# A change to a kernel

A Trainium2 kernel in raw Bass. Each change is traced through the code before it is run; then its result is given, and at the end why.

## The inputs

From the reference program:

~~~python
D_MODEL = 1024
BATCH = 1
SEQ = 1024
DEPTH = 2
GRID_W = 64
CTX_LEN = 256
D_MIX = D_MODEL
CONV_WIDTH = D_MIX // 4
CONV_KERNEL = 31
ATTN_WIDTH = D_MIX // 2
ATTN_HEAD_DIM = 64
ATTN_HEADS = ATTN_WIDTH // ATTN_HEAD_DIM
ATTN_KV_HEADS = 2
ATTN_GROUP = ATTN_HEADS // ATTN_KV_HEADS
ATTN_WINDOW = 128
ATTN_BLOCK = 128
ROPE_THETA = 10000.0
GLA_WIDTH = D_MIX - CONV_WIDTH - ATTN_WIDTH
GLA_HEADS = 4
GLA_DV = GLA_WIDTH // GLA_HEADS
GLA_DK = GLA_DV // 2
GLA_LOW_RANK = 16
GLA_TAU = 16.0
GLA_CHUNK = 64
NORM_EPS = 1e-6
NEG_INF = -1e30
F32 = jnp.float32
IN_COLUMNS = (
    ('a_val', CONV_WIDTH), ('a_glu', CONV_WIDTH), ('a_gate', CONV_WIDTH),
    ('b_q', ATTN_WIDTH), ('b_k', ATTN_KV_HEADS * ATTN_HEAD_DIM), ('b_v', ATTN_KV_HEADS * ATTN_HEAD_DIM), ('b_gate', ATTN_WIDTH),
    ('c_q', GLA_HEADS * GLA_DK), ('c_k', GLA_HEADS * GLA_DK), ('c_v', GLA_WIDTH),
    ('c_lr_f', GLA_LOW_RANK), ('c_lr_b', GLA_LOW_RANK), ('c_gate', GLA_WIDTH),
)
CHUNK = 64
def setup_inputs(seed=0):
    out = dict(first_inputs(seed))
    for name, value in second_inputs(seed + 1).items():
        if name != "x":
            out[name + "_2"] = value
    return out
def setup_inputs(seed=0):
    import zlib
    import numpy as np
    out = dict(_drawn_inputs(seed))
    spreads = {}
    factors = {'norm1_g_2': 4.268,
     'a_vnorm_g_2': 24.273,
     'a_bs_2': 7.157,
     'b_scale_2': 5.646,
     'c_norm_g_2': 8.0,
     'norm2_g_2': 5.067,
     'conv_b_2': 8.0}
    for name, (base, spread) in spreads.items():
        noise = np.random.default_rng([zlib.crc32(name.encode()), seed]).standard_normal(out[name].shape)
        drawn = base * np.exp(spread * noise) if base else spread * noise
        out[name] = jnp.asarray(drawn.astype(out[name].dtype))
    for name, factor in factors.items():
        out[name] = (out[name] * factor).astype(out[name].dtype)
    return out
~~~

## The kernel

This version passes the check below. Parts that the changes do not touch are left out, as marked.

~~~python
import numpy as np
import concourse.bass as bass
from concourse import mybir
from concourse.alu_op_type import AluOpType as ALU
F32 = mybir.dt.float32
F32R = mybir.dt.float32r
ACT = mybir.ActivationFunctionType
AX = mybir.AxisListType.X
P = 128
D = 1024
DT = D // P
S, C = 1024, 256
# ... lines 13 to 19 left out
HD = 64
# ... lines 21 to 26 left out
IN2 = ["sv0", "sv1", "su0", "su1", "x0", "x1"] + [f"{a}{j}" for j in range(4) for a in "qkvg"]
# ... lines 28 to 56 left out
SEQ = stream()
INDEX = {e[:3]: g for g, e in enumerate(SEQ)}
FIRST_CHUNK = np.cumsum([0] + [len(e[4]) for e in SEQ]).tolist()
def masks():
# ... lines 61 to 95 left out
    at, cols = {}, 0
    for n, a in parts:
        at[n] = (cols, a.shape[1])
        cols += a.shape[1]
    return at, np.concatenate([np.asarray(a, np.float32) for _, a in parts], 1)
# ... lines 101 to 115 left out
def two_mixers(nc, xT, cT, w_mod, w_in1, w_out1, w_up, vec1, vec2, vec3, sinks, gla_up,
               w_in2, w_out2, w_ffn, w_down, a_ws, a_bs, b_w, const, rope1, rope2, out, upto=None, dump=None):
    place = {}
    at = [16512]
# ... lines 120 to 149 left out
    at[0] = body
    h2_hi_ = put("h2_hi", DT * S, F32R)
    h2_lo_ = put("h2_lo", DT * S, F32R)
    h2_hi = h2_hi_[:, :].rearrange("p (j t) -> p j t", t=S)
    h2_lo = h2_lo_[:, :].rearrange("p (j t) -> p j t", t=S)
    work2 = at[0]
    n2 = (229368 - work2) // 4
# ... lines 157 to 159 left out
    wk2 = put("wk2", n2, where=work2)
    gw = put("gw", 2 * DT * T, where=body)
    class Area:
        def __init__(self, tensor, start, end):
            self.t, self.at, self.end = tensor, start, end
        def take(self, n):
            self.at += n
            assert self.at <= self.end, (self.at, self.end)
            return self.t[:, self.at - n:self.at]
    def k(name):
        c, n = CONST_AT[name]
        if name in ("dec", "qdec", "kdec"):
            c -= NC1
            return cst2[:, c:c + n]
        if c > NC1:
            c -= 2048
        return cst[:, c:c + n]
    a = Area(wk1, 0, n1)
    n_t, n_h, n_sq = [a.take(T) for _ in range(2)], [a.take(T) for _ in range(2)], [a.take(T) for _ in range(2)]
# ... lines 179 to 182 left out
    cv_u = [a.take(S + C + 4 * PAD) for _ in range(2)]
    cv_a = [a.take(T) for _ in range(2)]
    a = Area(wk1, 0, n1)
    at_kz = [a.take(T) for _ in range(2)]
# ... lines 187 to 190 left out
    at_s = [a.take(640) for _ in range(2)] + [x[:, 6, 0:640], x[:, 7, 0:640]]
    at_pt = [a.take(640) for _ in range(2)]
# ... lines 193 to 195 left out
    gl_g = [a.take(T) for _ in range(2)]
# ... lines 197 to 206 left out
    gl_x1 = [a.take(512) for _ in range(2)]
    gl_x2 = [a.take(256) for _ in range(2)]
    gl_kz = [a.take(1024) for _ in range(2)]
    gl_a = [a.take(512) for _ in range(2)]
    gl_tmp = a.take(512)
    gl_vz = [a.take(512) for _ in range(2)]
    gl_uz = a.take(512)
    gl_s = [a.take(256) for _ in range(6)]
    gl_dec = a.take(4 * NTT)
    gl_sq, gl_rs = gl_la, gl_e
    a = Area(wk2, 0, n2)
    m_t, m_h, m_sq = [a.take(S) for _ in range(2)], [a.take(S) for _ in range(2)], [a.take(S) for _ in range(2)]
    m_rs = a.take(S)
    xold2 = m_t
    a = Area(wk2, 0, n2)
    sg_v = [a.take(S) for _ in range(2)]
    sg_vz_ = a.take(NBLK * 512)
    sg_vz = sg_vz_.rearrange("p (t h e) -> p t h e", h=4, e=P)
# ... lines 225 to 240 stand in the diff
    a = Area(wk2, 2 * g_n * S, n2)
    ff_up = [a.take(S + 2) for _ in range(4)]
    ff_c = [a.take(S) for _ in range(2)]
    psum = [nc.alloc_psum_tensor(f"bank{i}", [P, 512], F32) for i in range(8)]
    scratch = [nc.dram_tensor(f"residual{i}", [P, DT, S], F32, kind="Internal").ap() for i in range(3)]
    names = """raw_in0 raw_in1 params_in x_in cond_in wm_in0 wm_in1 wm_in2 wm_in3 wm_in4 wm_in5 rope_in up_in
        w_split acc_ready acc_free0 acc_free1 acc_free2
# ... lines 248 to 257 left out
        m_tables sg_ready sg_turned sg_col_ready sg_vz_ready sg_sum sg_mixed po_in po_ready po_sum po_mixed
        re_clear re_cs_in re_raw_ready re_rot re_cos re_roped re_vt re_vt_turned re_v_in re_kt re_kd_ready re_kz_ready
# ... lines 260 to 262 left out
    sem = {n: nc.alloc_semaphore(n) for n in names}
# ... lines 264 to 283 left out
    def proj_index(l, name):
        return INDEX[("in1", l, IN1.index(name))]
    def psum_of(q):
        return psum[q % 3]
    with block:
        @block.sync
        def _(sp):
            def load_weights(g):
                kind, l, i, nk, _ = SEQ[g]
                if g >= 2:
                    sp.wait_ge(sem["w_split"], g - 1)
                src = {"in1": w_in1, "out1": w_out1, "in2": w_in2, "out2": w_out2, "up": w_ffn}.get(kind)
                if kind == "down":
                    grp, d = i
                    f0, f1 = GROUPS[grp]
                    src = w_down[l, d, :, f0 * P:f1 * P]
                else:
                    src = src[l, i]
# ... lines 302 to 307 left out
            def load_old(n, src, width, dst):
                if n >= 2:
                    sp.wait_ge(sem["res_ready"], n - 1)
                sp.dma_start(dst[n % 2][:, 0:width], src).then_inc(sem[f"xold_in{n % 2}"], 16)
# ... lines 312 to 322 left out
            for l in layers:
                for i, name in enumerate(IN1):
# ... lines 325 to 338 left out
                for d in range(DT):
                    load_weights(INDEX[("out1", l, d)])
# ... lines 341 to 351 left out
            if not upto or upto[0] == "two":
                sp.wait_ge(sem["fin_ready"], 8)
                sp.dma_start(scratch[1], x2).then_inc(sem["store1"], 16)
                sp.dma_start(cst2, const[:, NC1:NC1 + 2048]).then_inc(sem["m_tables"], 16)
                for l in layers:
                    for i, name in enumerate(IN2):
                        if name == "sv0":
                            sp.wait_ge(sem["h_ready"], 8 * (3 + 2 * l))
# ... lines 360 to 366 stand in the diff
                        load_weights(INDEX[("in2", l, i)])
                    if upto and upto[1] == l:
                        break
                    sp.wait_ge(sem["lo_ready"], 16 + 8 * (l + 1))
                    if l == 0:
# ... lines 372 to 374 left out
                    for d in range(DT):
                        load_weights(INDEX[("out2", l, d)])
# ... lines 377 to 379 left out
                    for f in range(NF):
                        load_weights(INDEX[("up", l, 2 * f)])
                        load_weights(INDEX[("up", l, 2 * f + 1)])
                        for d in range(DT if f in AFTER else 0):
                            load_weights(INDEX[("down", l, (AFTER[f], d))])
# ... lines 385 to 404 left out
        def _(pe):
            mm = nc.tensor.matmul
            ident = k("ident")
            def project_as_ready(g, hi, lo, ready, before):
                _, _, _, nk, chunks = SEQ[g]
                pe.wait_ge(sem["w_split"], g + 1)
                wh, wl = w_hi[:, (g % 2) * 1024:], w_lo[:, (g % 2) * 1024:]
                for ci in range(len(chunks)):
                    q = FIRST_CHUNK[g] + ci
                    if q >= 3:
                        pe.wait_ge(sem[f"acc_free{q % 3}"], q // 3)
                for kt in range(nk):
                    ws = slice(kt * P, (kt + 1) * P)
                    pe.wait_ge(sem[ready], before + kt + 1)
                    for ci, (t0, n) in enumerate(chunks):
                        o = psum_of(FIRST_CHUNK[g] + ci)[:, 0:n]
                        mm(o, wh[:, ws], hi[:, kt, t0:t0 + n], start=kt == 0, stop=False)
                        mm(o, wh[:, ws], lo[:, kt, t0:t0 + n], start=False, stop=False)
                        last = mm(o, wl[:, ws], hi[:, kt, t0:t0 + n], start=False, stop=kt == nk - 1)
                        if kt == nk - 1:
                            last.then_inc(sem["acc_ready"], 1)
            def project(g, hi, lo, f0=None, only=None):
                _, _, _, nk, chunks = SEQ[g]
                pe.wait_ge(sem["w_split"], g + 1)
                wh, wl = w_hi[:, (g % 2) * 1024:], w_lo[:, (g % 2) * 1024:]
                for ci, (t0, n) in enumerate(chunks):
                    if only is not None and ci != only:
                        continue
                    q = FIRST_CHUNK[g] + ci
                    if q >= 3:
                        pe.wait_ge(sem[f"acc_free{q % 3}"], q // 3)
                    o = psum_of(q)[:, 0:n]
                    for kt in range(nk):
                        ws = slice(kt * P, (kt + 1) * P)
                        at_ = kt if f0 is None else (f0 + kt) % NG
                        mm(o, wh[:, ws], hi[:, at_, t0:t0 + n], start=kt == 0, stop=False)
                        mm(o, wh[:, ws], lo[:, at_, t0:t0 + n], start=False, stop=False)
                        last = mm(o, wl[:, ws], hi[:, at_, t0:t0 + n], start=False, stop=kt == nk - 1)
                    last.then_inc(sem["acc_ready"], 1)
# ... lines 444 to 460 left out
            for l in layers:
# ... lines 462 to 499 left out
                def scores(i):
                    j, n, g = ATT[l][i]
                    lo, hi, _ = near(n)
# ... lines 503 to 510 left out
                def turn(i):
                    j, n, g = ATT[l][i]
                    lo, hi, _ = near(n)
# ... lines 514 to 518 left out
                def weigh(i):
                    j, n, g = ATT[l][i]
                    lo, hi, _ = near(n)
# ... lines 522 to 533 left out
                for j in range(4):
# ... lines 535 to 543 left out
                    for q in range(FIRST_CHUNK[proj_index(l, f"bg{j}") + 1] - 3, FIRST_CHUNK[proj_index(l, f"bg{j}") + 1]):
                        pe.wait_ge(sem[f"acc_free{q % 3}"], q // 3 + 1)
# ... lines 546 to 578 left out
                def sums(n):
# ... lines 580 to 586 left out
                    mm(psum[5][:, 3 * P:4 * P], k("aftb"), la[:, P:2 * P], start=True, stop=True).then_inc(sem["cum_ready"], 1)
# ... lines 588 to 623 left out
                sums(1)
                within(0)
                for n in range(NTT):
                    if n + 2 < NTT:
                        sums(n + 2)
# ... lines 629 to 631 left out
                def update_back(n):
# ... lines 633 to 635 left out
                    for c in range(2):
                        last = mm(psum[3 + n % 2][:, c * 256:(c + 1) * 256], gl_kdz[:, t, c, 1, :], gl_v[:, t, :], start=True, stop=True)
# ... lines 638 to 641 left out
                for n, t in enumerate(BORD):
                    gt = NTT * l + n
                    pe.wait_ge(sem["sb_ready"], gt + 1)
                    if outs or t < NBLK:
                        if n >= 2:
                            pe.wait_ge(sem["obb_added"], outputs(l, n) - 2)
                        for c in (1, 0):
                            for j in range(2):
                                last = mm(psum[5 + n % 2][:, j * P + c * 64:j * P + (c + 1) * 64],
# ... lines 651 to 657 left out
                for j in range(2):
                    for ci, (t0, w) in enumerate(chunks):
                        b, o = [(3, 0), (4, 0), (5, 0)][ci] if j == 0 else [(6, 0), (7, 0), (5, 256)][ci]
                        last = mm(psum[b][:, o:o + w], k("ones64"), gl_sq[:, j * T + t0:j * T + t0 + w], start=True, stop=True)
# ... lines 662 to 664 left out
                project_as_ready(INDEX[("out1", l, 0)], h_hi, h_lo, "lo_ready", 8 * l)
                for d in range(1, DT):
                    project(INDEX[("out1", l, d)], h_hi, h_lo)
# ... lines 668 to 672 left out
            for l in layers:
                nh = 8 * (3 + 2 * l)
                project_as_ready(INDEX[("in2", l, 0)], h2_hi, h2_lo, "h_ready", nh - 8)
                for i in range(1, 6):
                    project(INDEX[("in2", l, i)], h2_hi, h2_lo)
                pe.wait_ge(sem["sg_ready"], 2 * l + 2)
                for t in range(NBLK):
                    for j in range(2):
# ... lines 681 to 686 stand in the diff
                        for h in (2 * j, 2 * j + 1):
# ... lines 688 to 693 stand in the diff
                        pe.wait_ge(sem["sg_mixed"], 2 * (l + 1))
# ... lines 695 to 701 stand in the diff
                    if name[1] != "4":
                        project(INDEX[("in2", l, IN2.index(name))], h2_hi, h2_lo, only=ci)
                def rotate2(r, m):
                    pe.wait_ge(sem["re_raw_ready"], 2 * r + m + 1)
                    for ci in range(2):
                        last = mm(psum[3 + 2 * m + ci][:, :], k("rot"), re_raw[m][:, ci * 512:(ci + 1) * 512], start=True, stop=True)
                    last.then_inc(sem["re_rot"], 1)
                def turn2(b0, src, signal):
                    for t in range(NBLK):
                        last = nc.tensor.transpose(psum[b0 + t // 4][:, (t % 4) * P:(t % 4 + 1) * P], src[:, t * P:(t + 1) * P], ident)
                    last.then_inc(sem[signal], 1)
                def scores2(m):
                    for g in range(2):
                        for n in range(4):
                            sl = slice((4 * (m % 2) + n) * P, (4 * (m % 2) + n + 1) * P)
                            last = mm(psum[3 + g][:, n * P:(n + 1) * P], re_kz[g][:, sl], re_q[:, sl], start=True, stop=True)
                    last.then_inc(sem["re_scores"], 1)
                def output2(m):
# ... lines 720 to 723 left out
                    for n in range(4):
                        b = 4 * (m % 2) + n
                        o = psum[7][:, n * P:(n + 1) * P]
                        mm(o, re_vz[:, b, 0, :], re_a[:, n * P:(n + 1) * P], start=True, stop=False)
                        last = mm(o, re_vz[:, b, 1, :], re_a[:, 512 + n * P:512 + (n + 1) * P], start=False, stop=b == 0)
                        if b:
                            last = mm(o, re_u[:, (b - 1) * P:b * P], re_qd[:, b * P:(b + 1) * P], start=False, stop=True)
                    last.then_inc(sem["re_ysum"], 1)
                def mean2(m):
                    pe.wait_ge(sem["re_ycopied"], m + 1)
                    if m % 2:
                        pe.wait_ge(sem["re_cent"], m)
                    mm(psum[5][:, :], k("ones64"), re_y[:, (m % 2) * 512:(m % 2 + 1) * 512], start=True, stop=True).then_inc(sem["re_mean"], 1)
                def variance2(m):
                    pe.wait_ge(sem["re_sq_ready"], m + 1)
# ... lines 739 to 746 stand in the diff
                        pe.wait_ge(sem["re_am"], 2 * r)
                    rotate2(r, 0)
                    if r:
                        pe.wait_ge(sem["re_cent"], 2 * r)
# ... lines 751 to 757 left out
                    turn2(3, re_raw[0], "re_vt_turned")
# ... lines 759 to 763 left out
                    for t in range(NBLK):
                        last = mm(psum[5 + t // 4][:, (t % 4) * P:(t % 4 + 1) * P], re_kd[:, t * P:(t + 1) * P],
# ... lines 766 to 782 left out
                project_as_ready(INDEX[("out2", l, 0)], h2_hi, h2_lo, "lo_ready", 16 + 8 * l)
                for d in range(1, DT):
                    project(INDEX[("out2", l, d)], h2_hi, h2_lo)
                    add_square(4 + 2 * l, d - 1, CH_LAT, m_sq)
                add_square(4 + 2 * l, DT - 1, CH_LAT, m_sq)
                for f in range(NF):
                    if f == 0:
                        project_as_ready(INDEX[("up", l, 0)], h2_hi, h2_lo, "h_ready", nh)
                    else:
                        project(INDEX[("up", l, 2 * f)], h2_hi, h2_lo)
                    project(INDEX[("up", l, 2 * f + 1)], h2_hi, h2_lo)
                    if f in AFTER:
# ... lines 795 to 797 left out
                        for d in range(DT):
                            project(INDEX[("down", l, (g, d))], g_hi, g_lo, f0)
# ... lines 800 to 803 left out
        def _(act):
            A = nc.scalar.activation
            steps = [0]
            def link(ins):
                steps[0] += 1
                ins.then_inc(sem["act_step"], 1)
                act.wait_ge(sem["act_step"], steps[0])
            def square(n, j, src, sq):
                if j >= 2 or n:
                    act.wait_ge(sem["sq_used"], 8 * n + j - 1 if j >= 2 else 8 * n)
                A(sq[j % 2][:, 0:src.shape[-1]], src, ACT.Square).then_inc(sem["sq_ready"], 1)
# ... lines 815 to 832 left out
            for l in layers:
# ... lines 834 to 839 left out
                def evacuate(g, out_of, func, scale=1.0):
                    for ci, (t0, w) in enumerate(SEQ[g][4]):
                        q = FIRST_CHUNK[g] + ci
                        act.wait_ge(sem["acc_ready"], q + 1)
                        link(A(out_of(t0, w), psum_of(q)[:, 0:w], func, scale=scale))
                        act.sem_inc(sem[f"acc_free{q % 3}"], 1)
                act.wait_ge(sem["h_ready"], 8 * (l + 1))
                for j in range(2):
# ... lines 848 to 850 left out
                    for ci, (t0, w) in enumerate(SEQ[g][4]):
                        q = FIRST_CHUNK[g] + ci
                        act.wait_ge(sem["acc_ready"], q + 1)
                        link(A(cv_sig[:, t0:t0 + w], psum_of(q)[:, 0:w], ACT.Sigmoid))
                        act.sem_inc(sem[f"acc_free{q % 3}"], 1)
                        act.sem_inc(sem["glu_ready"], 1)
                for j in range(2):
                    g = proj_index(l, f"gate{j}")
                    for ci, (t0, w) in enumerate(SEQ[g][4]):
                        q = FIRST_CHUNK[g] + ci
                        act.wait_ge(sem["acc_ready"], q + 1)
                        link(A(x[:, j, t0:t0 + w], psum_of(q)[:, 0:w], ACT.Silu))
                        act.sem_inc(sem[f"acc_free{q % 3}"], 1)
# ... lines 864 to 886 left out
                for b, (t0, t1) in enumerate([(0, 4), (4, 8), (8, 10)]):
                    src = psum[3 + b][:, 0:(t1 - t0) * P].rearrange("p (t e) -> p t e", e=P)
# ... lines 889 to 892 left out
                def copy_context(i):
# ... lines 894 to 897 left out
                    A(at_s[i % 4][:, 0:C], psum[3][:, 0:C], ACT.Copy).then_inc(sem["sca_copied"], 1)
                def exponentials(i):
                    j, n, g = ATT[l][i]
                    s = ATT0[l] + i
                    lo, hi, _ = near(n)
# ... lines 903 to 910 left out
                def copy_turned(i):
                    s = ATT0[l] + i
                    j, n, g = ATT[l][i]
                    lo, hi, _ = near(n)
# ... lines 915 to 959 left out
                for t in range(NTT):
                    act.wait_ge(sem["turned"], NTT * l + t + 1)
                    A(gl_v[:, t, :], psum[3 + t % 5][:, 0:256], ACT.Copy).then_inc(sem["v_copied"], 1)
# ... lines 963 to 978 left out
                for n, t in enumerate(GORD):
                    if n + 2 < NTT:
                        decays(n + 2)
                    if outs or t < NBLK:
                        act.wait_ge(sem["ob_ready"], outputs(l, n))
                        A(x[:, 6:8, t * P:(t + 1) * P], psum[1][:, 0:256].rearrange("p (j t) -> p j t", t=P), ACT.Copy)\
# ... lines 985 to 991 left out
                for j in range(2):
                    for ci, (t0, w) in enumerate(chunks):
# ... lines 994 to 1001 left out
                for j in range(DT):
                    if j >= 6:
                        act.wait_ge(sem["gmix_ready"], 2 * l + j - 5)
                    A(h_hi[:, j, 0:end], x[:, j, 0:end], ACT.Copy).then_inc(sem["hi_ready"], 1)
# ... lines 1006 to 1010 left out
            def evacuate2(g, dst, func, scale=1.0):
                for ci, (t0, w) in enumerate(SEQ[g][4]):
                    q = FIRST_CHUNK[g] + ci
                    act.wait_ge(sem["acc_ready"], q + 1)
                    link(A(dst[:, t0:t0 + w], psum_of(q)[:, 0:w], func, scale=scale))
                    act.sem_inc(sem[f"acc_free{q % 3}"], 1)
            def final(n):
                for j in range(DT):
                    act.wait_ge(sem["t_ready"], 8 * n + j + 1)
                    link(A(x2[:, j], m_t[j % 2], ACT.Copy))
# ... lines 1021 to 1025 left out
            for l in layers:
                w2 = lambda name, i: v2[:, l * NV2 + V2[name] + i:l * NV2 + V2[name] + i + 1]
                norm(3 + 2 * l, m_rs, CH_LAT)
                rounded(3 + 2 * l, 2 + 2 * l, m_t, h2_hi, [(0, S, 0)], lambda j, r: 0.0)
                act.wait_ge(sem["h_ready"], 8 * (3 + 2 * l))
                for j in range(2):
                    evacuate2(INDEX[("in2", l, j)], sg_v[j], ACT.Gelu_apprx_tanh)
                    act.sem_inc(sem["sg_ready"], 1)
                for j in range(2):
                    evacuate2(INDEX[("in2", l, 2 + j)], x2[:, j], ACT.Gelu_apprx_tanh)
# ... lines 1036 to 1045 stand in the diff
                        last = A(x2[:, 2 + j, ci * 512:(ci + 1) * 512], psum[3 + ci][:, :], ACT.Copy, scale=w2("bs", j))
# ... lines 1047 to 1058 stand in the diff
                        act.wait_ge(sem["re_mixed"], m - 1)
                    A(re_y[:, (m % 2) * 512:(m % 2 + 1) * 512], psum[7][:, :], ACT.Copy).then_inc(sem["re_ycopied"], 1)
                def square2(m):
                    act.wait_ge(sem["re_cent"], m + 1)
                    if m:
                        act.wait_ge(sem["re_var"], m)
                    A(re_sq, re_y[:, (m % 2) * 512:(m % 2 + 1) * 512], ACT.Square).then_inc(sem["re_sq_ready"], 1)
                def inverse_deviation(m):
                    act.wait_ge(sem["re_var"], m + 1)
                    if m:
# ... lines 1069 to 1078 stand in the diff
                    act.wait_ge(sem["re_cos"], 2 * r + 1)
                    take(f"v{j}", 0, re_raw[0])
                    take(f"v{j}", 1, re_raw[0])
                    act.sem_inc(sem["re_vt"], 1)
                    take(f"g{j}", 0, x2[:, 4 + j], ACT.Silu)
                    act.wait_ge(sem["re_vt_turned"], r + 1)
                    act.wait_ge(sem["re_clear"], l + 1)
                    for b in range(2):
                        src = psum[3 + b][:, :].rearrange("p (t e) -> p t e", e=P)
                        A(re_v[:, b * 512:(b + 1) * 512], psum[3 + b][:, :], ACT.Copy)
                        for g in range(2):
                            last = A(re_vz[:, 4 * b:4 * b + 4, g, g * HD:(g + 1) * HD], src[:, :, g * HD:(g + 1) * HD], ACT.Copy)
                    last.then_inc(sem["re_v_in"], 1)
                    take(f"g{j}", 1, x2[:, 4 + j], ACT.Silu)
                    if j < 3:
                        take(f"q{j + 1}", 0, re_raw[0])
                    copy_output(2 * r)
                    if j < 3:
                        take(f"q{j + 1}", 1, re_raw[0])
                        act.sem_inc(sem["re_raw_ready"], 1)
                    copy_output(2 * r + 1)
                    square2(2 * r)
                    if j < 3:
                        act.wait_ge(sem["re_rot"], 2 * r + 2)
                        act.wait_ge(sem["re_cos"], 2 * r + 2)
                        take(f"k{j + 1}", 0, re_raw[1])
                    inverse_deviation(2 * r)
                    square2(2 * r + 1)
                    if j < 3:
                        take(f"k{j + 1}", 1, re_raw[1])
                        act.sem_inc(sem["re_raw_ready"], 1)
# ... lines 1110 to 1113 left out
                for j in range(DT):
                    A(h2_hi[:, j], x2[:, j], ACT.Copy).then_inc(sem["hi_ready"], 1)
# ... lines 1116 to 1119 left out
                rounded(4 + 2 * l, 3 + 2 * l, m_t, h2_hi, [(0, S, 0)], lambda j, r: 0.0)
                act.wait_ge(sem["h_ready"], 8 * (4 + 2 * l))
                act.wait_ge(sem["ff_pads"], l + 1)
                def up(f):
# ... lines 1124 to 1126 left out
                    for m in range(2):
                        evacuate2(INDEX[("up", l, 2 * f + m)], ff_up[2 * (f % 2) + m][:, 2:], ACT.Copy)
                    act.sem_inc(sem["ff_up_ready"], 1)
                for f in range(NF):
# ... lines 1131 to 1135 left out
                    A(g_hi[:, f % NG], ff_c[1], ACT.Copy).then_inc(sem["ff_hi"], 1)
# ... lines 1137 to 1142 left out
        def _(dve):
            V = nc.vector
            steps = [0]
            def link(ins):
                steps[0] += 1
                ins.then_inc(sem["dve_step"], 1)
                dve.wait_ge(sem["dve_step"], steps[0])
# ... lines 1150 to 1184 left out
            for l in layers:
# ... lines 1186 to 1197 left out
                for j in range(2):
                    g = proj_index(l, f"val{j}")
                    nq = len(SEQ[g][4])
                    for ci, (t0, w) in enumerate(SEQ[g][4]):
                        q = FIRST_CHUNK[g] + ci
                        dve.wait_ge(sem["glu_ready"], GLU0[l] + j * nq + ci + 1)
                        dve.wait_ge(sem["acc_ready"], q + 1)
                        off = PAD + t0 if t0 < S else 3 * PAD + t0
                        link(V.tensor_tensor(cv_u[j][:, off:off + w], psum_of(q)[:, 0:w], cv_sig[:, t0:t0 + w], ALU.mult))
                        dve.sem_inc(sem[f"acc_free{q % 3}"], 1)
                    dve.sem_inc(sem["u_ready"], 1)
                for j in range(2):
                    for i in range(CK):
                        for (o, u0, w) in [(0, 0, S), (S, S + 2 * PAD, C)][:1 if l else 2]:
                            src = cv_u[j][:, u0 + i:u0 + i + w]
                            dst = cv_a[j][:, o:o + w]
# ... lines 1214 to 1342 left out
                for n, t in enumerate(GORD):
# ... lines 1344 to 1347 left out
                    if outs or t < NBLK:
# ... lines 1349 to 1355 left out
                        link(V.tensor_tensor(gl_a[n % 2], gl_a[n % 2], gl_tmp, ALU.add))
# ... lines 1357 to 1367 left out
                for n, t in enumerate(BORD):
                    if n + 1 < NTT:
                        states_back(n + 1)
                    if outs or t < NBLK:
                        ts = slice(t * P, (t + 1) * P)
                        dve.wait_ge(sem["obb_ready"], outputs(l, n))
                        V.tensor_tensor(x[:, 6:8, ts], psum[5 + n % 2][:, 0:256].rearrange("p (j t) -> p j t", t=P), x[:, 6:8, ts], ALU.add)\
# ... lines 1375 to 1384 left out
                for j in range(DT):
                    dve.wait_ge(sem["hi_ready"], 8 * l + j + 1)
                    V.tensor_tensor(h_lo[:, j, 0:end], x[:, j, 0:end], h_hi[:, j, 0:end].bitcast(F32), ALU.subtract)\
                     .then_inc(sem["lo_ready"], 1)
                for d in range(DT):
                    n = 8 * l + d
                    g = INDEX[("out1", l, d)]
                    dve.wait_ge(sem[f"xold_in{n % 2}"], 16 * (n // 2 + 1))
                    for ci, (t0, w) in enumerate(SEQ[g][4]):
                        q = FIRST_CHUNK[g] + ci
                        c = 48 * l + 2 * (16 + d) + (t0 >= S)
                        dve.wait_ge(sem["acc_ready"], q + 1)
                        link(V.scalar_tensor_tensor(x[:, d, t0:t0 + w], psum_of(q)[:, 0:w], mod[:, c:c + 1],
                                                    xold1[n % 2][:, t0:t0 + w], ALU.mult, ALU.add))
                        dve.sem_inc(sem[f"acc_free{q % 3}"], 1)
# ... lines 1400 to 1403 left out
            for l in layers:
                w2 = lambda name, i: v2[:, l * NV2 + V2[name] + i:l * NV2 + V2[name] + i + 1]
                norm(3 + 2 * l, 2 + 2 * l, x2, m_t, m_rs, [(0, S, 0)], lambda j, r: w2("g1", j), h2_hi, h2_lo, lambda j, r: 0.0)
                dve.wait_ge(sem["h_ready"], 8 * (3 + 2 * l))
                dve.wait_ge(sem["m_tables"], 16 + 48 * (l + 1))
# ... lines 1409 to 1415 stand in the diff
                    src = psum[3 + t // 2][:, (t % 2) * 256:(t % 2 + 1) * 256].rearrange("p (h e) -> p h e", e=HD)
                    for o in range(2):
                        last = V.tensor_scalar(sg_vz[:, t, o:4:2, o * HD:(o + 1) * HD], src[:, o:4:2, :], sg_col[:, t:t + 1], None, ALU.mult)
                last.then_inc(sem["sg_vz_ready"], 1)
                for j in range(2):
                    dve.wait_ge(sem["sg_sum"], 2 * l + j + 1)
                    for hf in range(2):
                        tv = sg_tmp.rearrange("p (n t) -> p n t", t=P)
                        link(V.scalar_tensor_tensor(tv, psum[3 + 2 * j + hf][:, :].rearrange("p (n t) -> p n t", t=P), w2("vn", j),
                                                    sg_bs[:, j * P:(j + 1) * P].unsqueeze(1).broadcast_to([P, 4, P]), ALU.mult, ALU.add))
# ... lines 1426 to 1447 stand in the diff
                    for m, dst in enumerate((re_q, re_k)):
                        dve.wait_ge(sem["re_rot"], 2 * r + m + 1)
                        dve.wait_ge(sem["re_cos"], 2 * r + m + 1)
                        for ci in range(2):
                            sl = slice(ci * 512, (ci + 1) * 512)
                            b = psum[3 + 2 * m + ci][:, :]
                            link(V.tensor_tensor(b, b, re_cs[:, S + ci * 512:S + (ci + 1) * 512], ALU.mult))
                            link(V.tensor_tensor(dst[:, sl], dst[:, sl], b, ALU.add))
# ... lines 1456 to 1469 left out
                    for n in range(1, NBLK - 1):
                        link(V.scalar_tensor_tensor(re_u[:, n * P:(n + 1) * P], re_u[:, (n - 1) * P:n * P], k("gam")[:, j:j + 1],
                                                    re_u[:, n * P:(n + 1) * P], ALU.mult, ALU.add))
# ... lines 1473 to 1483 left out
                    for hf in range(2):
# ... lines 1485 to 1487 left out
                        link(V.tensor_tensor(ys, ys, psum[5][:, :], ALU.subtract))
# ... lines 1489 to 1499 left out
                for j in range(DT):
                    dve.wait_ge(sem["hi_ready"], 16 + 8 * l + j + 1)
                    V.tensor_tensor(h2_lo[:, j], x2[:, j], h2_hi[:, j].bitcast(F32), ALU.subtract).then_inc(sem["lo_ready"], 1)
                for d in range(DT):
# ... lines 1504 to 1506 left out
                    for ci, (t0, w) in enumerate(SEQ[g][4]):
                        q = FIRST_CHUNK[g] + ci
                        dve.wait_ge(sem["acc_ready"], q + 1)
                        link(V.tensor_tensor(x2[:, d, t0:t0 + w], psum_of(q)[:, 0:w], xold2[n % 2][:, t0:t0 + w], ALU.add))
                        dve.sem_inc(sem[f"acc_free{q % 3}"], 1)
# ... lines 1512 to 1517 left out
                for f in range(NF):
# ... lines 1519 to 1523 left out
                    def add_down(count):
                        for _, (d, ci) in zip(range(count), adds):
                            q, (t0, w) = FIRST_CHUNK[INDEX[("down", l, (AFTER[f], d))]] + ci, CH_LAT[ci]
                            dve.wait_ge(sem["acc_ready"], q + 1)
                            link(V.tensor_tensor(x2[:, d, t0:t0 + w], psum_of(q)[:, 0:w], x2[:, d, t0:t0 + w], ALU.add))
                            dve.sem_inc(sem[f"acc_free{q % 3}"], 1)
# ... lines 1530 to 1553 left out
        def _(pool):
            G = nc.gpsimd
            steps = [0]
            def link(ins):
                steps[0] += 1
                ins.then_inc(sem["pool_step"], 1)
                pool.wait_ge(sem["pool_step"], steps[0])
            def split_weights(g):
                kind, l, i, nk, _ = SEQ[g]
                o = (g % 2) * 1024
                sl = slice(o, o + nk * P)
                pool.wait_ge(sem[f"raw_in{g % 2}"], 16 * (g // 2 + 1))
                if g >= 2:
                    pool.wait_ge(sem["acc_ready"], FIRST_CHUNK[g - 1])
                link(G.tensor_copy(w_hi[:, sl], raw[:, sl]))
                link(G.tensor_tensor(w_lo[:, sl], raw[:, sl], w_hi[:, sl].bitcast(F32), ALU.subtract))
                pool.sem_inc(sem["w_split"], 1)
            for l in layers:
                for i in range(6):
                    split_weights(proj_index(l, IN1[i]))
                split_weights(proj_index(l, "bk"))
# ... lines 1575 to 1590 left out
                split_weights(proj_index(l, "bv"))
                cosines(5 * l)
                for j in range(4):
                    split_weights(proj_index(l, f"q{j}"))
                    split_weights(proj_index(l, f"bg{j}"))
                    cosines(5 * l + 1 + j)
                for name in IN1[16:]:
                    split_weights(proj_index(l, name))
# ... lines 1599 to 1601 left out
                for n, t in enumerate(GORD):
# ... lines 1603 to 1620 left out
                    pool.sem_inc(sem["gvz_ready"], 1)
                if upto and upto[0] == "in" and upto[1] == l:
                    return
                for d in range(DT):
                    split_weights(INDEX[("out1", l, d)])
# ... lines 1626 to 1632 stand in the diff
                link(G.memset(re_kz[0][HD:P, :], 0.0))
                link(G.memset(re_kz[1][0:HD, :], 0.0))
                link(G.memset(re_vz_, 0.0))
                pool.sem_inc(sem["re_clear"], 1)
                pool.wait_ge(sem["re_cs_in"], 16 * (l + 1))
                w2i = lambda name: INDEX[("in2", l, IN2.index(name))]
                def cosines2(r, m, dst):
                    pool.wait_ge(sem["re_raw_ready"], 2 * r + m + 1)
                    if r:
                        pool.wait_ge(sem["re_ysum"], 2 * r)
                    link(G.tensor_tensor(dst, re_raw[m], re_cs[:, 0:S], ALU.mult))
# ... lines 1644 to 1651 stand in the diff
                    cosines2(r, 1, re_k)
                    if j < 3:
                        split_weights(w2i(f"q{j + 1}"))
                    pool.wait_ge(sem["re_roped"], 2 * r + 2)
                    for g in range(2):
# ... lines 1657 to 1660 left out
                    if j < 3:
                        split_weights(w2i(f"k{j + 1}"))
                if upto and upto[1] == l:
                    return
                for d in range(DT):
                    split_weights(INDEX[("out2", l, d)])
                for f in range(NF):
                    split_weights(INDEX[("up", l, 2 * f)])
                    split_weights(INDEX[("up", l, 2 * f + 1)])
                    for d in range(DT if f in AFTER else 0):
                        split_weights(INDEX[("down", l, (AFTER[f], d))])
_NAMES = ["xT", "cT", "w_mod", "w_in1", "w_out1", "w_up", "vec1", "vec2", "vec3", "sinks", "gla_up",
          "w_in2", "w_out2", "w_ffn", "w_down", "a_ws", "a_bs", "b_w", "const", "rope1", "rope2"]
def lay_out(v):
    f = lambda a: np.ascontiguousarray(a, dtype=np.float32)
    def tiles(w, cols):
        w = np.asarray(w)
        out = np.zeros((w.shape[0], len(cols), P, w.shape[1] // P, P), np.float32)
        for i, c in enumerate(cols):
# ... lines 1680 to 1742 left out
~~~

## The check

Each version is built for the chip and then run in the instruction-level simulator with its race detector on. The run must end, and the outputs must be finite and agree with the reference within bounds. A version can fail by a data race, a semaphore race, a deadlock, NaN or inf, wrong values, a read of memory that it has not written, or a refusal by the build. The simulator fills memory that was never written with NaN and refuses most reads of bytes that still belong to an earlier tile. The race detector takes semaphore waits and drains, with what follows from them, as order. Queue order serves between TensorE's matmuls and transposes, except in the row-tile case below; on another engine it does not order a compute instruction's write after an earlier compute instruction's read, whatever the distance. It also counts as data races, when nothing orders them, two engines on one PSUM bank and 32-partition quadrant, reads included; two matmuls from different row tiles of one tiling mode into one bank and quadrant; and two Pool instructions in which different Q7 cores both read or both write the same 16 partitions, the cores being counted from each operand's start partition. A wait on an engine's compute instruction covers its earlier compute instructions. Most reads of SBUF or PSUM bytes last written under another tensor's name are refused, padding included.

## Change 1, to the kernel above

~~~diff
--- before.py
+++ after.py
@@ -225,16 +225,18 @@
     sg_sq, sg_ws, sg_bs, sg_tmp, sg_col = a.take(256), a.take(512), a.take(256), a.take(512), a.take(8)
     po_x = [a.take(S + 16) for _ in range(2)]
     po_s = [a.take(S + 16) for _ in range(2)]
-    po_p, po_w = a.take(S), a.take(256)
+    po_p, po_w = [a.take(S) for _ in range(2)], a.take(256)
+    assert a.at <= n2 - 2 * S
+    re_raw = [wk2[:, n2 - 2 * S:n2 - S], wk2[:, n2 - S:n2]]
     a = Area(wk2, 0, n2)
     re_cs, re_q, re_k = a.take(2 * S), a.take(S), a.take(S)
-    re_raw = [a.take(S) for _ in range(2)]
     re_kz = [a.take(S) for _ in range(2)]
     re_v, re_vz_ = a.take(S), a.take(2 * S)
     re_vz = re_vz_.rearrange("p (t g e) -> p t g e", g=2, e=P)
     re_kd, re_qd, re_y = a.take(S), a.take(S), a.take(S)
     re_a, re_u = a.take(S), a.take(S)
     re_sq, re_rs = a.take(512), a.take(512)
+    assert a.at <= n2 - 2 * S
     g_n = NG
     g_hi = put("g_hi", g_n * S, F32R, where=work2)[:, :].rearrange("p (f t) -> p f t", t=S)
     g_lo = put("g_lo", g_n * S, F32R, where=work2 + g_n * S * 4)[:, :].rearrange("p (f t) -> p f t", t=S)
@@ -360,7 +362,7 @@
                             sp.dma_start(sg_ws, a_ws[l]).then_inc(sem["m_tables"], 16)
                             sp.dma_start(sg_bs, a_bs[l]).then_inc(sem["m_tables"], 16)
                             sp.dma_start(po_w, b_w[l]).then_inc(sem["m_tables"], 16)
-                        if name == "q0":
+                        if name == "g0":
                             sp.wait_ge(sem["po_mixed"], 2 * (l + 1))
                             sp.wait_ge(sem["sg_mixed"], 2 * (l + 1))
                             sp.dma_start(re_cs, rope2).then_inc(sem["re_cs_in"], 16)
@@ -681,6 +683,7 @@
                         o = (t % 2) * 256 + j * P
                         last = nc.tensor.transpose(psum[3 + t // 2][:, o:o + P], sg_v[j][:, t * P:(t + 1) * P], ident)
                 last.then_inc(sem["sg_turned"], 1)
+                project(INDEX[("in2", l, IN2.index("q0"))], h2_hi, h2_lo)
                 pe.wait_ge(sem["sg_vz_ready"], l + 1)
                 for j in range(2):
                     for n in range(NBLK):
@@ -688,6 +691,7 @@
                             last = mm(psum[3 + 2 * j + n // 4][:, (n % 4) * P:(n % 4 + 1) * P], sg_vz[:, n, h, :],
                                       sg_ws[:, h * P:(h + 1) * P], start=h % 2 == 0, stop=h % 2 == 1)
                     last.then_inc(sem["sg_sum"], 1)
+                project(INDEX[("in2", l, IN2.index("k0"))], h2_hi, h2_lo)
                 for j in range(2):
                     pe.wait_ge(sem["po_ready"], 2 * l + j + 1)
                     if j == 0:
@@ -695,7 +699,7 @@
                     else:
                         pe.wait_ge(sem["po_mixed"], 2 * l + 1)
                     for ci in range(2):
-                        last = mm(psum[3 + ci][:, :], po_w[:, j * P:(j + 1) * P], po_p[:, ci * 512:(ci + 1) * 512], start=True, stop=True)
+                        last = mm(psum[3 + ci][:, :], po_w[:, j * P:(j + 1) * P], po_p[j][:, ci * 512:(ci + 1) * 512], start=True, stop=True)
                     last.then_inc(sem["po_sum"], 1)
                 pe.wait_ge(sem["po_mixed"], 2 * (l + 1))
                 def part(name, ci):
@@ -739,8 +743,6 @@
                     if m % 2:
                         pe.wait_ge(sem["re_sd"], m)
                     mm(psum[6][:, :], k("ones64"), re_sq, start=True, stop=True).then_inc(sem["re_var"], 1)
-                for name in ("q0", "k0"):
-                    project(INDEX[("in2", l, IN2.index(name))], h2_hi, h2_lo)
                 for j in range(4):
                     r = 4 * l + j
                     if r:
@@ -1036,10 +1038,20 @@
                 for j in range(2):
                     evacuate2(INDEX[("in2", l, 4 + j)], po_x[j][:, 16:], ACT.Copy)
                     act.sem_inc(sem["po_in"], 1)
+                def take(name, ci, dst, func=ACT.Copy):
+                    g = INDEX[("in2", l, IN2.index(name))]
+                    q, (t0, w) = FIRST_CHUNK[g] + ci, SEQ[g][4][ci]
+                    act.wait_ge(sem["acc_ready"], q + 1)
+                    link(A(dst[:, t0:t0 + w], psum_of(q)[:, 0:w], func))
+                    act.sem_inc(sem[f"acc_free{q % 3}"], 1)
                 act.wait_ge(sem["sg_turned"], l + 1)
                 for t in range(NBLK):
                     link(A(sg_sq, psum[3 + t // 2][:, (t % 2) * 256:(t % 2 + 1) * 256], ACT.Square, accum_out=sg_col[:, t:t + 1]))
                 A(sg_col, sg_col, ACT.Sqrt, bias=EPS, scale=1.0 / 256).then_inc(sem["sg_col_ready"], 1)
+                for m, name in enumerate(("q0", "k0")):
+                    for ci in range(2):
+                        take(name, ci, re_raw[m])
+                    act.sem_inc(sem["re_raw_ready"], 1)
                 for j in range(2):
                     act.wait_ge(sem["po_sum"], 2 * l + j + 1)
                     for ci in range(2):
@@ -1047,12 +1059,6 @@
                     last.then_inc(sem["po_mixed"], 1)
                 act.wait_ge(sem["po_mixed"], 2 * (l + 1))
                 act.wait_ge(sem["sg_mixed"], 2 * (l + 1))
-                def take(name, ci, dst, func=ACT.Copy):
-                    g = INDEX[("in2", l, IN2.index(name))]
-                    q, (t0, w) = FIRST_CHUNK[g] + ci, SEQ[g][4][ci]
-                    act.wait_ge(sem["acc_ready"], q + 1)
-                    link(A(dst[:, t0:t0 + w], psum_of(q)[:, 0:w], func))
-                    act.sem_inc(sem[f"acc_free{q % 3}"], 1)
                 def copy_output(m):
                     act.wait_ge(sem["re_ysum"], m + 1)
                     if m >= 2:
@@ -1069,10 +1075,6 @@
                         act.wait_ge(sem["re_mixed"], m)
                     link(A(re_rs, psum[6][:, :], ACT.Ln, bias=EPS))
                     A(re_rs, re_rs, ACT.Exp, scale=-0.5).then_inc(sem["re_sd"], 1)
-                for m, name in enumerate(("q0", "k0")):
-                    for ci in range(2):
-                        take(name, ci, re_raw[m])
-                    act.sem_inc(sem["re_raw_ready"], 1)
                 for j in range(4):
                     r = 4 * l + j
                     act.wait_ge(sem["re_rot"], 2 * r + 1)
@@ -1409,7 +1411,22 @@
                 link(V.memset(sg_vz_, 0.0))
                 link(V.memset(sg_ws.rearrange("p (h t) -> p h t", t=P)[64:P, :, 0:64], 0.0))
                 for b in po_x + po_s:
-                    V.memset(b[:, 0:16], 0.0)
+                    last = V.memset(b[:, 0:16], 0.0)
+                link(last)
+                for j in range(2):
+                    dve.wait_ge(sem["po_in"], 2 * l + j + 1)
+                    sums = [po_x[j]]
+                    for d in range(2 if j == 0 else 4):
+                        src, dst = sums[-1], po_s[d % 2]
+                        link(V.tensor_tensor(dst[:, 16:], src[:, 16:], src[:, 16 - 2 ** d:16 - 2 ** d + S], ALU.add))
+                        sums.append(dst)
+                    for g in range(2):
+                        rs_ = slice(g * 64, (g + 1) * 64)
+                        sm = sums[-2 + g]
+                        link(V.scalar_tensor_tensor(po_p[j][rs_, :], sm[rs_, 16:], k("winv")[rs_, j:j + 1], po_x[j][rs_, 16:], ALU.mult, ALU.subtract))
+                        link(V.tensor_tensor(po_p[j][rs_, 0:16], sm[rs_, 16:32], k("cinv")[rs_, j * 16:(j + 1) * 16], ALU.mult))
+                        link(V.tensor_tensor(po_p[j][rs_, 0:16], po_p[j][rs_, 0:16], po_x[j][rs_, 16:32], ALU.subtract))
+                    dve.sem_inc(sem["po_ready"], 1)
                 dve.wait_ge(sem["sg_col_ready"], l + 1)
                 link(V.reciprocal(sg_col, sg_col))
                 for t in range(NBLK):
@@ -1426,22 +1443,6 @@
                         xs = x2[:, j, hf * 512:(hf + 1) * 512]
                         link(V.tensor_tensor(xs, xs, sg_tmp, ALU.mult))
                     dve.sem_inc(sem["sg_mixed"], 1)
-                for j in range(2):
-                    dve.wait_ge(sem["po_in"], 2 * l + j + 1)
-                    if j:
-                        dve.wait_ge(sem["po_sum"], 2 * l + j)
-                    sums = [po_x[j]]
-                    for d in range(2 if j == 0 else 4):
-                        src, dst = sums[-1], po_s[d % 2]
-                        link(V.tensor_tensor(dst[:, 16:], src[:, 16:], src[:, 16 - 2 ** d:16 - 2 ** d + S], ALU.add))
-                        sums.append(dst)
-                    for g in range(2):
-                        rs_ = slice(g * 64, (g + 1) * 64)
-                        sm = sums[-2 + g]
-                        link(V.scalar_tensor_tensor(po_p[rs_, :], sm[rs_, 16:], k("winv")[rs_, j:j + 1], po_x[j][rs_, 16:], ALU.mult, ALU.subtract))
-                        link(V.tensor_tensor(po_p[rs_, 0:16], sm[rs_, 16:32], k("cinv")[rs_, j * 16:(j + 1) * 16], ALU.mult))
-                        link(V.tensor_tensor(po_p[rs_, 0:16], po_p[rs_, 0:16], po_x[j][rs_, 16:32], ALU.subtract))
-                    dve.sem_inc(sem["po_ready"], 1)
                 dve.wait_ge(sem["re_cs_in"], 16 * (l + 1))
                 for j in range(4):
                     r = 4 * l + j
@@ -1626,7 +1627,7 @@
                 if upto and upto[0] == "layer" and upto[1] == l:
                     return
             for l in layers:
-                for i in range(7):
+                for i in range(8):
                     split_weights(INDEX[("in2", l, i)])
                 pool.wait_ge(sem["po_mixed"], 2 * (l + 1))
                 pool.wait_ge(sem["sg_mixed"], 2 * (l + 1))
@@ -1644,8 +1645,6 @@
                     pool.sem_inc(sem["re_cos"], 1)
                 for j in range(4):
                     r = 4 * l + j
-                    if j == 0:
-                        split_weights(w2i("k0"))
                     split_weights(w2i(f"v{j}"))
                     cosines2(r, 0, re_q)
                     split_weights(w2i(f"g{j}"))
~~~

### Trace

1. The hunks in order:
   - Layout: `po_p` becomes two tiles of S; `re_raw` leaves the `re_*` area for the last 2·S columns of `wk2`; two asserts are added.
   - SP: the `re_cs` load and its two waits move from before q0 to before g0.
   - PE: q0 is projected after the sg transposes and k0 after the sg sums (banks 0 to 2); pooling matmuls read `po_p[j]`; the later q0/k0 projections go.
   - ACT: `take` is defined earlier; q0/k0 evacuation moves in front of the `po_sum` waits.
   - DVE: the last pad memset is linked; pooling moves before `sg_col_ready`; the `po_sum` wait goes.
   - Pool: it splits 8 weights up front; the `j == 0` split of k0 goes.

2. Space. The first area is sg_v 2048, sg_vz 4096, small sg tiles 256+512+256+512+8=1544, po_x 2080, po_s 2080, po_p 2048, po_w 256: 14152 floats. The `re_*` area without raw is 4096 (cs, q, k) + 2048 (kz) + 3072 (v, vz) + 3072 (kd, qd, y) + 2048 (a, u) + 1024 = 15360. The second assert therefore needs n2 >= 17408. The old area took 15360+2048 = 17408 and passed the `Area` assert, so both new asserts hold, the first with 1208 floats to spare.

3. Does early `re_raw` overwrite something live? It starts at or above 15360. The sg/po tiles end at 14152 and the norm tiles (`m_t` to `m_rs`) at 7168. In layer 1 the layer 0 feed-forward tiles may lie there, but ACT writes only after `act.wait_ge(sem["h_ready"], 8 * (3 + 2 * l))`. That norm needs x2 complete, hence every down projection and the ff work feeding them. Layer 0 readers of `re_raw` also precede `out2`. The overlap is ordered. Writer and readers all use `wk2`, so the tensor name matches too.

4. The other `re_*` tiles from `re_kz` on shift down by 2048. `re_kz` now spans 4096..6144, over the end of `sg_vz` and over `m_sq`; `re_v` spans 6144..7168, over `m_rs`; `re_vz` spans 7168..9216, over small sg tiles and `po_x`. Pool clears kz and vz only after `po_mixed` and `sg_mixed` reach 2(l+1). `sg_mixed` follows DVE's last `sg_tmp` use and, through `sg_sum`, PE's `sg_vz` reads. `po_mixed` follows `po_sum`, which needed `po_ready`, so the reads of po_x and po_s are done. ACT waits for both before writing `re_v`. At the layer's end, squares for `out2` into `m_sq` depend on `acc_ready` from matmuls after all `scores2`; a wait on PE covers the earlier kz reads. The memsets that precede `ff_pads` are on omitted lines; nothing printed puts them before `out2`.

5. Weight pipeline. Let b be sv0's index: q0=b+6, k0=b+7, v0=b+8, g0=b+9. SP loads v0 after `w_split` >= b+7, meaning q0 is split, with no wait for po or sg. Before g0 it waits for `po_mixed`. Could Pool need g0 first? Pool splits through k0, waits for po/sg, clears, waits for `re_cs_in`, then splits v0, whose raw data is loaded. g0 comes after. The k0 split waits for `acc_ready` >= FIRST_CHUNK[q0], which means x1 is done. The v0 split waits for FIRST_CHUNK[k0], meaning q0's matmuls, so the parity slot is free. No cycle arises.

6. PE, ACT and DVE together. PE: x1, transposes, q0, wait `sg_vz_ready`, sg sums, k0, wait `po_ready`, pooling. ACT: evacuate x0/x1, squares, `sg_col_ready`, q0, k0, then `po_sum`. DVE: `po_in` 2l+1 and 2l+2, pooling, then `sg_col_ready`, vz, sg mixing.
   - q0 needs `acc_free` from x0/x1 chunks; ACT frees them before waiting for `sg_turned`.
   - DVE's pooling needs only `po_in` from ACT, given before the squares.
   - ACT sits in k0 until PE passes `sg_vz_ready`; DVE can supply that, because `sg_col_ready` was raised before q0.
   - PE's pooling needs `sg_mixed` (DVE after `sg_sum`) and, for j=1, `po_mixed` 2l+1 (ACT after k0). k0 was already issued.
   The chain ends.

7. The removed wait `po_sum` >= 2l+j protected a single `po_p` against j=1 overwriting it while PE read j=0. Now j=0 and j=1 have disjoint tiles, and the matmul names `po_p[j]`. Layer 1's write follows a whole layer, with `po_mixed` in its past. `po_s` is reused by j=1, but every operation on it is linked, so the reads are finished.

8. Pads. d=0 reads columns 15.. of `po_x`; d=3 reads from 16-8=8 of `po_s[0]`. Pads 0..15 are memset, and `link(last)` waits on the fourth memset, which covers the earlier three. ACT writes only `16:`. Sums for j=0 are [x, s0, s1]; for j=1 [x, s0, s1, s0, s1]; `sums[-2+g]` names the last two, still intact. The partition halves start at 0 or 64 for every operand alike, so the quadrant hazard on VectorE in the Trainium skill does not arise.

9. PSUM. Is a bank shared by two engines? Transposes use banks 3 to 6: ACT squares them, signals `sg_col_ready`, then DVE reads them, then PE writes sums after `sg_vz_ready`. ACT's new work in that interval touches only banks 0 to 2. Each of those is read after `acc_ready` q+1 and rewritten after `acc_free`, raised behind a link. Pooling writes banks 3/4 after `sg_mixed` 2(l+1), and the second pass after ACT's copy. The first rotations write 3/4 after PE's `po_mixed` 2(l+1) wait, and 5/6 after `sg_mixed`. The bank-by-quadrant collision rule of the Trainium skill is met by waits.

10. Semaphore counts. `re_raw_ready` reaches 2r+1 and 2r+2 with r=4l: 1, 2 in layer 0 and 9, 10 in layer 1, in the old order from ACT alone. Chunk order on PE is still sv0..x1, q0, k0, v0, so `acc_ready` stays aligned with q. `re_cs_in` rises by 16 a layer.

11. `po_w` now lies at 13896..14152, loaded after `h_ready` and behind the same `m_tables` wait, 16+48(l+1). The later `re_cs` load still overwrites `sg_v` only after both mixed semaphores; DVE and Pool wait for `re_cs_in` before cosine or sine reads.

12. No fault is found on the printed lines. The riskiest access is ACT's early write of `re_raw` while the sg and po tiles are live; `assert a.at <= n2 - 2 * S` closes it in space, and the `h_ready` wait closes it against older tiles. The removed `po_sum` wait is closed by the second `po_p`. The forecast is a pass, with the residual risk in omitted lines that use the shifted tiles.

Verdict before the run: it passes the check (chance of passing: 88 in 100).

### Result

The version passed the check.

## Why change 1 passed

A near version failed with a data race:

~~~text
RaceCondition: Single-core race (core 0)
READ(wk2_67) without proper synchronization with prior op WRITE(wk2_67) which is DVE instruction #1657, but this READ is only synchronized with DVE instructions through #1656.
Prior Instruction I-27998 : DVE Memset wait:S[dve_step]>=960 out=[dt.float32@wk2_67_set+7688:[[17470, 128], [1, 16]]] mode=Const constant=0 
Current Instruction I-28003 : DVE TensorTensor wait:S[po_in]>=1 out=[dt.float32@wk2_67_set+9784:[[17470, 128], [1, 1024]]] in=[dt.float32@wk2_67_set+7704:[[17470, 128], [1, 1024]], dt.float32@wk2_67_set+7703:[[17470, 128], [1, 1024]]] op=AluOpType.add  update:S[dve_step]++1
~~~

From that version to this one:

~~~diff
--- before.py
+++ after.py
@@ -363,5 +363,5 @@
                             sp.dma_start(sg_bs, a_bs[l]).then_inc(sem["m_tables"], 16)
                             sp.dma_start(po_w, b_w[l]).then_inc(sem["m_tables"], 16)
-                        if name == "q0":
+                        if name == "g0":
                             sp.wait_ge(sem["po_mixed"], 2 * (l + 1))
                             sp.wait_ge(sem["sg_mixed"], 2 * (l + 1))
@@ -1412,5 +1412,6 @@
                 link(V.memset(sg_ws.rearrange("p (h t) -> p h t", t=P)[64:P, :, 0:64], 0.0))
                 for b in po_x + po_s:
-                    V.memset(b[:, 0:16], 0.0)
+                    last = V.memset(b[:, 0:16], 0.0)
+                link(last)
                 for j in range(2):
                     dve.wait_ge(sem["po_in"], 2 * l + j + 1)
~~~

The tightest place is the start of pooling on DVE, which now comes right after the pad memsets. In the kernel before the change, linked operations such as `link(V.reciprocal(sg_col, sg_col))` stood between them; that wait also covered the four memsets.

Moving pooling up removes that cover. `dve.wait_ge(sem["po_in"], ...)` orders ACT's writes, not DVE's own. The near version shows it: I-27998 clears 16 columns at 7688, the pad of `po_x[0]`. I-28003, the d=0 add, reads from 7703, the pad's last column, yet is synchronized only through #1656, while the memset is #1657. Here `last = V.memset(...)` and `link(last)` make DVE wait for the fourth memset. By the check's rule, a wait on an engine's compute instruction covers its earlier compute instructions, so all four pads are ordered.

The SP hunk matters separately. With the waits at `"q0"`, SP would hold q0's weights until `sg_mixed`. PE would stop at q0's projection before the sg sums that `sg_mixed` needs. That is a deadlock by the code (not run: the race came first). With `"g0"`, q0, k0 and v0 load without those waits.

The separate `po_p[j]` tiles replace the removed `po_sum` wait. `re_raw` at the end of `wk2` stays clear of the live tiles.

On a chip. No chip run of this version is shown, and a pass in the simulator leaves that open.

The trace in hindsight. The forecast was right. Step 8 decided it: `link(last)` covers the pads. Step 5 closed the load cycle, step 7 the removed `po_sum` wait, and step 3 the early `re_raw` write.

Step 2 is false in "the first with 1208 floats to spare". The message's row of 17470 floats gives n2 - 2·S = 15422, and 15422 - 14152 = 1270; 1208 is only the lower bound from n2 >= 17408. The second assert has 62 spare.

The result settles, for the simulator, the doubt about omitted lines that use the shifted tiles. Step 4 left the memsets before `ff_pads` to such lines.

To carry over. When a block on VectorE moves up to directly behind its own unlinked writes, find which linked instruction used to cover them and check that a wait on their completion or an explicit drain still precedes the first read; a wait for another engine's work that does not itself follow from their completion, such as `po_in` here, does not serve. When a projection moves ahead of a stage, check that its weight load does not wait for that stage.
